# A change to a kernel

A Trainium2 kernel in raw Bass. Each change is traced through the code before it is run; then its result is given, and at the end why.

## The inputs

From the reference program:

~~~python
D_MODEL = 1024
BATCH = 1
SEQ = 512
DEPTH = 1
DEC_BATCH = 1
DEC_SEQ = 64
PAST_LEN = 128
CHUNK = 64
GLA_HEADS = 4
GLA_DK = D_MODEL // (2 * GLA_HEADS)
GLA_DV = D_MODEL // GLA_HEADS
GLA_RANK = 16
GLA_GATE_TAU = 16.0
DSA_HEADS = 8
DSA_KV_HEADS = 2
DSA_HEAD_DIM = 64
IDX_HEADS = 4
IDX_DIM = 64
IDX_SCALE = (IDX_HEADS * IDX_DIM) ** -0.5
TOPK_MAX = 256
QUERY_BLOCK = 128
FFN_DIM = 2816
CONV_W = 3
EPS = 1e-6
IN_SIZES = (GLA_HEADS * GLA_DK, GLA_HEADS * GLA_DK, GLA_HEADS * GLA_DV, GLA_RANK, GLA_HEADS * GLA_DV,
            DSA_HEADS * DSA_HEAD_DIM, DSA_KV_HEADS * DSA_HEAD_DIM, DSA_KV_HEADS * DSA_HEAD_DIM,
            IDX_HEADS * IDX_DIM, IDX_DIM, IDX_HEADS, 2 * D_MODEL)
D_IN = sum(IN_SIZES)
kernel_name = 'gla_dsa_convffn_stream_step'
_drawn_inputs = setup_inputs
def setup_inputs(seed: int = 0) -> dict:
    key = jax.random.key(seed)
    ks = jax.random.split(key, 24)
    nrm = jax.random.normal
    f32 = jnp.float32
    G, hd = DSA_KV_HEADS, DSA_HEAD_DIM
    def gain(k, n):
        return 1.0 + 0.02 * nrm(k, (DEPTH, n), f32)
    return {
        'x_prompt': nrm(ks[0], (BATCH, SEQ, D_MODEL), f32),
        'x_sample': nrm(ks[1], (DEC_BATCH, DEC_SEQ, D_MODEL), f32),
        'cache_k': nrm(ks[2], (DEPTH, DEC_BATCH, PAST_LEN, G, hd), f32),
        'cache_v': nrm(ks[3], (DEPTH, DEC_BATCH, PAST_LEN, G, hd), f32),
        'cache_k_idx': nrm(ks[4], (DEPTH, DEC_BATCH, PAST_LEN, IDX_DIM), f32),
        'state_gla': nrm(ks[5], (DEPTH, DEC_BATCH, GLA_HEADS, GLA_DK, GLA_DV), f32),
        'state_ffn_conv': nrm(ks[6], (DEPTH, DEC_BATCH, CONV_W - 1, 2 * FFN_DIM), f32),
        'attn_pre_norm': gain(ks[7], D_MODEL),
        'w_in': nrm(ks[8], (DEPTH, D_MODEL, D_IN), f32) * D_MODEL ** -0.5,
        'w_gla_gate_up': nrm(ks[9], (DEPTH, GLA_RANK, GLA_HEADS * GLA_DK), f32) * GLA_RANK ** -0.5,
        'b_gla_gate': 0.1 * nrm(ks[10], (DEPTH, GLA_HEADS * GLA_DK), f32),
        'gla_head_norm': gain(ks[11], GLA_DV),
        'w_branch_gla': nrm(ks[12], (DEPTH, GLA_HEADS * GLA_DV, D_MODEL), f32) * (GLA_HEADS * GLA_DV) ** -0.5,
        'w_branch_dsa': nrm(ks[13], (DEPTH, DSA_HEADS * hd, D_MODEL), f32) * (DSA_HEADS * hd) ** -0.5,
        'w_out': nrm(ks[14], (DEPTH, D_MODEL, D_MODEL), f32) * D_MODEL ** -0.5,
        'attn_post_norm': gain(ks[15], D_MODEL),
        'ffn_pre_norm': gain(ks[16], D_MODEL),
        'w_up': nrm(ks[17], (DEPTH, D_MODEL, 2 * FFN_DIM), f32) * D_MODEL ** -0.5,
        'conv_w': nrm(ks[18], (DEPTH, CONV_W, 2 * FFN_DIM), f32) * CONV_W ** -0.5,
        'conv_b': 0.02 * nrm(ks[19], (DEPTH, 2 * FFN_DIM), f32),
        'w_down': nrm(ks[20], (DEPTH, FFN_DIM, D_MODEL), f32) * FFN_DIM ** -0.5,
        'ffn_post_norm': gain(ks[21], D_MODEL),
    }
def setup_inputs(seed=0):
    import zlib
    import numpy as np
    out = dict(_drawn_inputs(seed))
    spreads = {}
    factors = {'gla_head_norm': 3.579,
     'attn_post_norm': 3.464,
     'ffn_pre_norm': 2.861,
     'conv_b': 3.493,
     'ffn_post_norm': 4.74}
    for name, (base, spread) in spreads.items():
        noise = np.random.default_rng([zlib.crc32(name.encode()), seed]).standard_normal(out[name].shape)
        drawn = base * np.exp(spread * noise) if base else spread * noise
        out[name] = __import__('jax').numpy.asarray(drawn.astype(out[name].dtype))
    for name, factor in factors.items():
        out[name] = (out[name] * factor).astype(out[name].dtype)
    return out
~~~

## The kernel

This version passes the check below. Parts that the changes do not touch are left out, as marked.

~~~python
from contextlib import ExitStack
import concourse.bass as bass
from concourse import mybir
F32 = mybir.dt.float32
F32R = mybir.dt.float32r
U32 = mybir.dt.uint32
ACT = mybir.ActivationFunctionType
ALU = mybir.AluOpType
P = 128
D = 1024
KD = D // P
SEQ = 512
DEC = 64
PAST = 128
T = DEC + SEQ
HALF = T // 2
CHUNK = 64
GH, DK, DV = 4, 128, 256
RANK = 16
TAU = 16.0
QH, KVH, HD = 8, 2, 64
IH, ID = 4, 64
IDX_SCALE = (IH * ID) ** -0.5
# ... lines 24 to 30 left out
(O_GQ, O_GK, O_GV, O_LOW, O_GR, O_AQ, O_AK, O_AV, O_IQ, O_IK, O_IW, O_GATE) = [
    sum(IN_SIZES[:i]) for i in range(len(IN_SIZES))]
TILES = 5
# ... lines 34 to 39 left out
def tok(tt):
    return slice(0, P) if tt == 0 else slice(DEC + P * (tt - 1), DEC + P * tt)
def prompt(tt, first):
    return slice(first + P * (tt - 1), first + P * tt)
def rows(tt):
    return DEC if tt == 0 else P
def keys(tt):
    return slice(0, PAST + DEC) if tt == 0 else slice(PAST + DEC, PAST + DEC + P * tt)
def width(tt):
    return PAST + DEC if tt == 0 else P * tt
# ... lines 50 to 105 left out
        for tt in range(TILES):
# ... lines 107 to 117 left out
IDX_TILES = [0, 2, 3, 4]
ATT_TILES = [1, 0, 2, 3, 4]
NATT = len(ATT_TILES) * QH
GLA_STEPS = [(s, t) for t in range(TILES) for s in "ab"]
AT_IDX, AT_ATT = 5, 13
ATT_ROOM = 1800
ATT_SLOTS = [n for n, s in enumerate(SLOTS) if n >= AT_ATT and s.kind != "z"][:NATT + 4]
AT_GLA = ATT_SLOTS[-1] + 1
AT_NORM = AT_GLA + len(GLA_STEPS) + 2
def plan_aux():
    aux = {}
# ... lines 129 to 136 stand in the diff
        put(AT_GLA + i + (i > 0), ("gla", i))
    put(0, ("coef", 0))
# ... lines 139 to 147 stand in the diff
    while n < len(rounds):
        if SLOTS[s - 1].kind != "z":
            room += 1000 if s < AT_IDX + len(IDX_TILES) else 1600 if s < AT_ATT else ATT_ROOM
# ... lines 151 to 185 left out
def layer_kernel(nc, A, O):
# ... lines 187 to 189 left out
    with ExitStack() as ctx:
        base = (nc.sbuf_base + 63) // 64 * 64
        def at(name, shape, dtype, offset):
            size = 4
            for d in shape[1:]:
                size *= d
            assert base + offset + size <= nc.sbuf_usable_end, name
            return nc.alloc_sbuf_tensor_at(name, shape, dtype, offset=base + offset)
        def sem(name):
            return ctx.enter_context(nc.semaphore(name))
        ps = ctx.enter_context(nc.psum_tensor("ps", [P, 8, 512], F32))
# ... lines 201 to 206 left out
        ident = at("ident", [P, P], F32, o)
        ones = at("ones", [P, P], F32, o + 512)
# ... lines 209 to 213 left out
        iws = at("iws", [P, TILES, IH], F32, o + 7200)
# ... lines 215 to 219 left out
        qk = at("qk", [P, 2 * GH, T], F32, o + 20480)
        gq, gk, got = qk[:, 0:GH, :], qk[:, GH:2 * GH, :], qk
        gates_in = at("gates_in", [P, 4, T], F32, o + 20480)
# ... lines 223 to 243 stand in the diff
        o3 = o2 + 28928
        score = [at(f"score{i}", [P, width(tt)], F32, o3 + off)
                 for i, (tt, off) in enumerate(zip(IDX_TILES, (0, 768, 1792, 3328)))]
        bias0 = at("bias0", [P, P], F32, o3 + 5376)
        lg = at("lg", [P, 3, 512], F32, o3 + 5888)
# ... lines 249 to 285 left out
        negmax, rowsum, rinv = small[:, 24:27], small[:, 28:32], small[:, 32:34]
# ... lines 287 to 289 left out
        ebl_tile = small[:, 96:96 + GH * TILES].rearrange("p (h t) -> p h t", h=GH)
        col_gate, col_hn = cols[:, 88:92], cols[:, 92:94]
        cw0, cw1, cw2, cbias = cols[:, 0:44], cols[:, 44:88], cols[:, 96:140], cols[:, 140:184]
# ... lines 293 to 299 stand in the diff
        consts_ready = sem("consts_ready")
        coefs_turned, coefs_ready = sem("coefs_turned"), sem("coefs_ready")
        stats_primed = sem("stats_primed")
# ... lines 303 to 308 stand in the diff
        logits_done, masked, probs_ready = sem("logits_done"), sem("masked"), sem("probs_ready")
# ... lines 310 to 313 left out
        gla_a, gla_b = sem("gla_scores_done"), sem("gla_tile_done")
# ... lines 315 to 322 stand in the diff
        merged, mhi_ready, mlo_ready = sem("merged"), sem("mhi_ready"), sem("mlo_ready")
# ... lines 324 to 337 left out
        out_ready, stored, y_stored = sem("out_ready"), sem("stored"), sem("y_stored")
        w_in, w_up, w_down = A["w_in"][0], A["w_up"][0], A["w_down"][0]
        def cols_of(w, c0, n, k0=0, k=KD):
            return w[k0 * P:(k0 + k) * P, c0:c0 + n].rearrange("(k p) c -> p k c", p=P)
# ... lines 342 to 345 left out
        def panel_loads(p):
            kind, i = PANELS[p]
            slot = raw[:, p % 2, :]
            def dst(k, n):
# ... lines 350 to 358 stand in the diff
                         cols_of(w_in, O_AQ + (2 * i + b + 4 * half) * HD, HD)) for b in range(2) for half in range(2)]
# ... lines 360 to 412 left out
        def _(sp):
# ... lines 414 to 424 left out
            for p in range(UP0 + 2):
# ... lines 426 to 429 left out
                if p == 1:
                    ck, cv = A["cache_k"][0, 0], A["cache_v"][0, 0]
                    sp.dma_start(cache[:, 0, :], ck.rearrange("s g d -> s (g d)")).then_inc(cache_loaded, 16)
# ... lines 433 to 441 stand in the diff
                    sp.wait_ge(lo_ready, UP0 + j - 1)
                    for d, s in up_loads(j, up_slot(r)):
                        sp.dma_start(d, s).then_inc(raw_loaded[up_slot(r)], 16)
            for p in range(DOWN0, NP):
                load(p)
            sp.wait_ge(x1_saved, 16 * TILES)
            sp.wait_ge(h_ready, plain_rows_done(KF // 2 - 1, 1, 1))
# ... lines 449 to 462 left out
        def _(pool):
            chain = [0]
            def link(ins):
                chain[0] += 1
                ins.then_inc(pool_chain, 1)
                pool.wait_ge(pool_chain, chain[0])
# ... lines 469 to 480 left out
            nc.gpsimd.memset(ones[:, :], 1.0).then_inc(consts_ready, 1)
            link(nc.gpsimd.memset(cmask[:, :, :], 1.0))
            nc.gpsimd.affine_select(out=cmask[:, :, :], in_=cmask[:, :, :], compare_op=ALU.is_ge, fill=0.0, base=0,
# ... lines 484 to 506 stand in the diff
                    pool.wait_ge(unit_free[slot.unit % 2], slot.unit // 2 + 1)
                    dst = silu_dram[slot.i] if slot.kind == "gr" else gate_dram[slot.i + (8 if slot.kind == "gb" else 0)]
# ... lines 509 to 514 stand in the diff
                            pool.wait_ge(o_ready, len(ATT_TILES))
                            nc.gpsimd.memset(scm[:, :, :], 0.0).then_inc(pads_zero, 1)
                            nc.gpsimd.memset(krem_t[:, :, :], 0.0).then_inc(pads_zero, 1)
                            pool.wait_ge(decay_used, 3 * GH)
# ... lines 519 to 625 left out
        def _(act):
            chain = [0]
            def link(ins):
                chain[0] += 1
                ins.then_inc(act_chain, 1)
                act.wait_ge(act_chain, chain[0])
# ... lines 632 to 645 left out
            def square(tt):
                act.wait_ge(x_loaded[tt], 16)
                nc.scalar.activation(junk[0:rows(tt), :], x_tok[0:rows(tt), tt, :], ACT.Square,
                                     accum_out=ssq[0:rows(tt), tt:tt + 1]).then_inc(sumsq_ready, 1)
# ... lines 650 to 668 left out
            split(1)
# ... lines 670 to 678 stand in the diff
                src = ps[:, pair:pair + 2, 0:HALF]
                free = unit_free[u % 2]
                act.wait_ge(unit_done, u + 1)
                if slot.kind == "aq":
                    nc.scalar.activation(feat(aqt[:, i, :]), src, ACT.Copy).then_inc(free, 1)
                elif slot.kind == "iq":
                    nc.scalar.activation(feat(iqt[:, i, :]), src, ACT.Copy).then_inc(free, 1)
                elif slot.kind == "gq":
                    nc.scalar.activation(feat(gq[:, i, :]), src, ACT.Copy, scale=DK ** -0.5).then_inc(free, 1)
# ... lines 688 to 694 left out
                elif slot.kind == "z":
                    if i >= 1:
                        act.wait_ge(decay_used, 3 * i)
                    nc.scalar.activation(feat(tmp[:, 0, :]), src, ACT.Identity, bias=col_gate[:, i:i + 1]).then_inc(free, 1)
                else:
                    n = {"gr": 0, "ga": 8, "gb": 16}[slot.kind] + i
                    if n >= 2:
# ... lines 702 to 707 stand in the diff
                    nc.scalar.activation(cols[:, 0:94], ps[:, 7, 0:94], ACT.Copy)
# ... lines 709 to 723 stand in the diff
                    if n >= 1:
                        act.wait_ge(scored, n)
# ... lines 726 to 736 stand in the diff
# ... lines 737 to 742 left out
# ... lines 743 to 748 stand in the diff
                        tt = ATT_TILES[t]
                        act.wait_ge(o_turned, t + 1)
                        k = rows(tt)
                        nc.scalar.activation(aqt[:, :, tok(tt).start:tok(tt).start + k],
                                             ps[:, 4 + (n + 1) % 2, :].rearrange("p (b c) -> p b c", b=4)[:, :, 0:k], ACT.Copy).then_inc(o_ready, 1)
                elif op == "soft":
                    z, a, b = tmp[:, 0, :], tmp[:, 1, :], tmp[:, 2, :]
                    act.wait_ge(unit_free[Z_UNIT[n] % 2], Z_UNIT[n] // 2 + 1)
# ... lines 757 to 759 left out
                elif op == "decay":
                    z, a, b = tmp[:, 0, :], tmp[:, 1, :], tmp[:, 2, :]
                    act.wait_ge(diff_ready, n + 1)
                    nc.scalar.activation(b, b, ACT.Exp, scale=1.0 / TAU).then_inc(decay_exp, 1)
                    nc.scalar.activation(z, a, ACT.Exp, scale=1.0 / TAU).then_inc(decay_exp, 1)
# ... lines 765 to 767 left out
                    nc.scalar.activation(a, a, ACT.Exp, scale=-1.0 / TAU).then_inc(decay_exp, 1)
                elif op == "gla":
# ... lines 770 to 776 stand in the diff
                    else:
                        act.wait_ge(gla_b, tt + 1)
                        k = rows(tt)
# ... lines 780 to 782 left out
                elif op == "square":
# ... lines 784 to 790 stand in the diff
                        act.wait_ge(head_out, n)
                    nc.scalar.activation(feat(tmp[:, 2, :]), ps[:, 4:6, 0:HALF], ACT.Sqrt, scale=1.0 / DV, bias=eps)\
                        .then_inc(head_root, 1)
                elif op == "gsplit":
                    act.wait_ge(head_out, n + 1)
                    nc.scalar.activation(ghi[:, 2 * n:2 * n + 2, :], got[:, 2 * n:2 * n + 2, :], ACT.Copy).then_inc(ghi_ready, 1)
                elif op == "dsplit":
                    act.wait_ge(stored, 16 * 6)
# ... lines 799 to 823 left out
            def row_squares(job, t, jk, y):
# ... lines 825 to 833 left out
                nc.scalar.activation(jk[0:k, 0:512], src, ACT.Square,
                                     accum_out=wsq[0:k, 2 * tt + job.n:2 * tt + job.n + 1]).then_inc(wide_squared, 1)
                act.wait_ge(wide_squared, i)
            def row_root(tt, n, base):
                act.wait_ge(first_half, base + tt + 1)
                k = rows(tt)
                nc.scalar.activation(wsum[0:k, tt:tt + 1], wsq[0:k, 2 * tt + n:2 * tt + n + 1], ACT.Sqrt, scale=1.0 / D,
                                     bias=wfirst[0:k, tt:tt + 1]).then_inc(yroot_ready, 1)
# ... lines 842 to 943 left out
            def up_pair(i):
# ... lines 945 to 950 left out
                first_tap(i, 1, 0, False)
            act.wait_ge(x1_saved, 16 * TILES)
            act.wait_ge(xn2_ready, TILES)
            act.wait_ge(pads_zero, 12)
            token_hi(0)
            token_hi(1)
            plain_rows(0, 0, 0)
# ... lines 958 to 1011 left out
        def _(dve):
            chain = [0]
            def link(ins):
                chain[0] += 1
                ins.then_inc(dve_chain, 1)
                dve.wait_ge(dve_chain, chain[0])
# ... lines 1018 to 1051 left out
            rest(TILES - 1)
# ... lines 1053 to 1069 stand in the diff
                    sc = score[n]
                    dve.wait_ge(relu_ready, 4 * n + 1)
                    link(nc.vector.tensor_scalar(sc[:, :], relus[:, 0, 0:w], iws[:, tt, 0:1], None, ALU.mult))
# ... lines 1073 to 1089 left out
                elif op == "att":
                    if n < NATT:
                        tt = ATT_TILES[n // QH]
                        w = width(tt)
# ... lines 1094 to 1100 stand in the diff
                                                       scale=-HD ** -0.5, scalar=3.0e38, op0=ALU.add, op1=ALU.min,
                                                       accum_out=negmax[:, n % 3:n % 3 + 1]).then_inc(masked, 1)
                    m = n - 3
                    if 0 <= m < NATT:
                        h = m % QH
                        dve.wait_ge(probs_ready, m + 1)
                        link(nc.vector.reciprocal(rinv[:, m % 2:m % 2 + 1], rowsum[:, m % 4:m % 4 + 1]))
                        dve.wait_ge(pv_done, m + 1)
                        if m >= QH and h == 0:
                            dve.wait_ge(o_turned, m // QH)
# ... lines 1111 to 1116 stand in the diff
                    link(nc.vector.scalar_tensor_tensor(out=z, in0=z, scalar=0.0, in1=a, op0=ALU.min, op1=ALU.subtract))
                    link(nc.vector.tensor_tensor_scan(a, restart[:, :], z, 0.0, ALU.mult, ALU.add))
                    ac = a.rearrange("p (n c) -> p n c", c=CHUNK)
                    nc.vector.tensor_tensor(b.rearrange("p (n c) -> p n c", c=CHUNK),
                                            ac[:, :, CHUNK - 1:CHUNK].to_broadcast([P, NCH, CHUNK]), ac, ALU.subtract).then_inc(diff_ready, 1)
                elif op == "apply":
# ... lines 1123 to 1126 left out
                    nc.vector.tensor_tensor(gq[:, n, :], gq[:, n, :], z, ALU.mult).then_inc(decay_used, 1)
                    dve.wait_ge(decay_exp, 3 * n + 3)
                    nc.vector.tensor_tensor(gk[:, n, :], gk[:, n, :], a, ALU.mult).then_inc(decay_used, 1)
                elif op == "gla":
                    step, tt = GLA_STEPS[n]
                    if step == "a":
                        if tt == 0:
                            dve.wait_ge(decay_exp, 3 * GH)
# ... lines 1135 to 1141 stand in the diff
                        dve.wait_ge(gla_b, tt + 1)
# ... lines 1143 to 1148 stand in the diff
                    link(nc.vector.reciprocal(rs, rs))
# ... lines 1150 to 1155 left out
                    ins.then_inc(head_out, 1)
# ... lines 1157 to 1365 left out
            link(nc.vector.tensor_tensor(t1, b12, b11, ALU.subtract))
            nc.vector.tensor_tensor(t2, b22, t1, ALU.subtract).then_inc(t_made, 2)
            nc.vector.tensor_tensor(t3, b22, b12, ALU.subtract).then_inc(t_made, 1)
            dve.wait_ge(t_made, 2)
            nc.vector.tensor_tensor(t4, b21, t2, ALU.subtract).then_inc(t_made, 1)
            dve.wait_ge(pads_zero, 12)
            conv(0, 0, 0)
            plain_split(1, 0)
            conv(0, 0, 1)
            gated(0, 0)
# ... lines 1376 to 1422 left out
        def _(pe):
# ... lines 1424 to 1473 left out
            def main(slot):
# ... lines 1475 to 1479 left out
                if starts:
                    unit_waits(pe, u)
# ... lines 1482 to 1487 stand in the diff
                elif slot.kind == "gv":
# ... lines 1489 to 1506 left out
            def aux(op, n):
                if op == "coef":
# ... lines 1509 to 1511 left out
                    pe.transpose(ps[:, 7, 184:272], coef_rows[0:88, 2, :], ident[0:88, 0:88]).then_inc(coefs_turned, 1)
                elif op == "keyt":
                    pe.wait_ge(coefs_ready, 1)
                    pe.wait_ge(consts_ready, 4)
                    pe.wait_ge(kv_copied, TILES)
# ... lines 1517 to 1559 stand in the diff
                        if m >= 1:
# ... lines 1561 to 1565 left out
                    if 0 <= m < NATT:
# ... lines 1567 to 1569 left out
                            pe.wait_ge(o_scaled, m)
# ... lines 1571 to 1579 stand in the diff
                    m = n - 4
                    if m >= 0 and m % QH == QH - 1:
# ... lines 1582 to 1585 left out
                elif op == "gla":
                    step, tt = GLA_STEPS[n]
                    stream = 0 if tt == 0 else 1
                    if step == "a":
# ... lines 1590 to 1604 left out
                                                start=True, stop=True)
# ... lines 1606 to 1612 stand in the diff
                        pe.wait_ge(sc_masked, tt + 1)
                        for h in range(GH):
# ... lines 1615 to 1621 left out
                elif op == "norm":
                    pe.wait_ge(sq_ready, n + 1)
                    if n == 0:
                        pe.wait_ge(state_ready, TILES)
# ... lines 1626 to 1634 stand in the diff
                for op, n in AUX.get(s, []):
                    aux(op, n)
            pe.wait_ge(glo_ready, GH)
# ... lines 1638 to 1779 left out
def kernel(**inputs):
# ... lines 1781 to 1784 left out
    arrays, A, O = {}, {}, {}
    for name in _INS:
        a = np.ascontiguousarray(inputs[name])
        arrays[f"in_{name}"] = a
        A[name] = nc.dram_tensor(f"in_{name}", a.shape, F32, kind="ExternalInput").ap()
    for name, shape in _OUTS:
        O[name] = nc.dram_tensor(f"out_{name}", shape, F32, kind="ExternalOutput").ap()
# ... lines 1792 to 1794 left out
~~~

## The check

Each version is built for the chip and then run in the instruction-level simulator with its race detector on. The run must end, and the outputs must be finite and agree with the reference within bounds. A version can fail by a data race, a semaphore race, a deadlock, NaN or inf, wrong values, a read of memory that it has not written, or a refusal by the build. The simulator fills memory that was never written with NaN and refuses most reads of bytes that still belong to an earlier tile. The race detector takes semaphore waits and drains, with what follows from them, as order. Queue order serves between TensorE's matmuls and transposes, except in the row-tile case below; on another engine it does not order a compute instruction's write after an earlier compute instruction's read, whatever the distance. It also counts as data races, when nothing orders them, two engines on one PSUM bank and 32-partition quadrant, reads included; two matmuls from different row tiles of one tiling mode into one bank and quadrant; and two Pool instructions in which different Q7 cores both read or both write the same 16 partitions, the cores being counted from each operand's start partition. A wait on an engine's compute instruction covers its earlier compute instructions. Most reads of SBUF or PSUM bytes last written under another tensor's name are refused, padding included.

## Change 1, to the kernel above

~~~diff
--- before.py
+++ after.py
@@ -129,8 +129,13 @@
     def put(s, op):
         aux.setdefault(s, []).append(op)
     put(2, ("keyt", 0))
+    put(AT_IDX - 1, ("isplit", 0))
     for i in range(len(IDX_TILES)):
+        if i + 1 < len(IDX_TILES):
+            put(AT_IDX + i, ("isplit", i + 1))
         put(AT_IDX + i, ("idx", i))
+    put(ATT_SLOTS[NATT] + 1, ("past", 0))
+    put(AT_ATT - 1, ("qsplit", 0))
     for n, s in enumerate(ATT_SLOTS):
         put(s, ("att", n))
     for i in range(len(GLA_STEPS)):
@@ -139,9 +144,9 @@
     put(AT_NORM, ("dsplit", 0))
     for h in range(GH):
         put(AT_NORM + 4 * h, ("square", h))
-        put(AT_NORM + 4 * h + 1, ("norm", h))
-        put(AT_NORM + 4 * h + 2, ("scale", h))
-        put(AT_NORM + 4 * h + 4, ("gsplit", h))
+        put(AT_NORM + 4 * h + 2, ("norm", h))
+        put(AT_NORM + 4 * h + 3, ("scale", h))
+        put(AT_NORM + 4 * h + 5, ("gsplit", h))
     rounds = [(i, r) for i, tt in enumerate(IDX_TILES) for r in range((TOPK_S if tt == 0 else TOPK_P) // 8)]
     s = AT_IDX + 1
     n, room = 0, 0
@@ -223,21 +228,25 @@
         gpost = at("gpost", [P, D], F32, o + 20480 + 9216)
         gffn = at("gffn", [P, D], F32, o + 20480 + 9216 + 4096)
         o1 = o + 38912
-        iz = at("iz", [P, 2, PAST + T], F32, o1)
+        izr = at("izr", [P, 2, PAST + T], F32R, o1)
         iqt = at("iqt", [P, 2, T], F32, o1 + 5632)
         krem = at("krem", [P, GH, T], F32, o1)
-        kz = at("kz", [P, 2, PAST + T], F32, o1 + 10240)
-        kvi = at("kvi", [P, TILES, 404], F32, o1 + 15872)
+        k_hi = at("k_hi", [P, KVH, PAST + T], F32R, o1 + 10240)
+        k_idx = at("k_idx", [P, TILES, 256], F32, o1 + 15872)
+        q_split = at("q_split", [P, QH, P], F32R, o1 + 15872)
+        v_low = at("v_low", [P, TILES, 148], F32, o1 + 15872 + 5120)
         cache = at("cache", [P, 3, P], F32, o1 + 23968)
-        glow = at("glow", [P, T], F32, o1 + 25504)
-        wgu = at("wgu", [P, GH * DK], F32, o1 + 27808)
+        glow = at("glow", [P, T], F32R, o1 + 25504)
+        wgu = at("wgu", [P, GH * DK], F32R, o1 + 27808)
         glo = at("glo", [P, KD, T], F32R, o1)
         dhi = at("dhi", [P, 4, T], F32R, o1 + 18432)
         x_re = at("x_re", [P, TILES, D], F32, o1)
         o2 = o1 + 29856
         aqt = at("aqt", [P, 4, T], F32, o2)
         state = at("state", [P, 2, GH, DV], F32, o2 + 9216)
+        k_lo = at("k_lo", [P, KVH, PAST + T], F32R, o2 + 9216)
         tmp = at("tmp", [P, 3, T], F32, o2 + 17408)
+        wgu_in = at("wgu_in", [P, GH * DK], F32, o2 + 17408)
         stage = at("stage", [P, 2, T], F32, o2 + 24320)
         gpre = at("gpre", [P, D], F32, o2 + 24320)
         junk = at("junk", [P, D], F32, o2 + 17408)
@@ -293,7 +302,8 @@
         cstate = cols[:, 184:272]
         x_loaded = [sem(f"x_loaded{tt}") for tt in range(TILES)]
         gpre_loaded, coefs_loaded, cache_loaded = sem("gpre_loaded"), sem("coefs_loaded"), sem("cache_loaded")
-        state_loaded = sem("state_loaded")
+        wgu_loaded, past_loaded = sem("wgu_loaded"), sem("past_loaded")
+        gates_hi, gates_split = sem("gates_hi"), sem("gates_split")
         raw_loaded = [sem("raw_loaded0"), sem("raw_loaded1")]
         hi_ready, lo_ready, panel_used = sem("hi_ready"), sem("lo_ready"), sem("panel_used")
         act_chain, dve_chain, pool_chain = sem("act_chain"), sem("dve_chain"), sem("pool_chain")
@@ -303,6 +313,7 @@
         sumsq_ready, root_ready, xn_ready = sem("sumsq_ready"), sem("root_ready"), sem("xn_ready")
         x_turned, xhi_ready, xlo_ready = sem("x_turned"), sem("xhi_ready"), sem("xlo_ready")
         kv_done, kv_copied, keys_turned, keys_ready = sem("kv_done"), sem("kv_copied"), sem("keys_turned"), sem("keys_ready")
+        keys_hi, q_hi_ready, q_ready = sem("keys_hi"), sem("q_hi_ready"), sem("q_ready")
         unit_done, unit_free = sem("unit_done"), [sem("unit_free0"), sem("unit_free1")]
         tanh_ready, stage_saved = sem("tanh_ready"), [sem("stage_saved0"), sem("stage_saved1")]
         dots_done, relu_ready, scored = sem("dots_done"), sem("relu_ready"), sem("scored")
@@ -315,8 +326,8 @@
         k_scaled, q_scaled = sem("k_scaled"), sem("q_scaled")
         pads_zero, krem_ready, sc_masked, state_ready, got_copied = (
             sem("pads_zero"), sem("krem_ready"), sem("sc_masked"), sem("state_ready"), sem("got_copied"))
-        sq_ready, norm_summed, head_root, head_out = (
-            sem("sq_ready"), sem("norm_summed"), sem("head_root"), sem("head_out"))
+        sq_made, sq_ready, norm_summed, head_root, head_out = (
+            sem("sq_made"), sem("sq_ready"), sem("norm_summed"), sem("head_root"), sem("head_out"))
         silu_loaded, ghi_ready, glo_ready, dhi_ready, dlo_ready = (
             sem("silu_loaded"), sem("ghi_ready"), sem("glo_ready"), sem("dhi_ready"), sem("dlo_ready"))
         gates_loaded = [sem("gates_loaded0"), sem("gates_loaded1")]
@@ -350,9 +361,10 @@
                 return slot[:, 0:k * n].rearrange("p (k n) -> p k n", k=k)
             if kind == "kv":
                 d = dst(4, 340)
-                return [(d[:, :, 0:256], cols_of(w_in, O_AK, 256, 4 * i, 4)),
-                        (d[:, :, 256:324], cols_of(w_in, O_IK, ID + IH, 4 * i, 4)),
-                        (d[:, :, 324:340], cols_of(w_in, O_LOW, RANK, 4 * i, 4))]
+                return [(d[:, :, 0:128], cols_of(w_in, O_AK, KVH * HD, 4 * i, 4)),
+                        (d[:, :, 128:196], cols_of(w_in, O_IK, ID + IH, 4 * i, 4)),
+                        (d[:, :, 196:212], cols_of(w_in, O_LOW, RANK, 4 * i, 4)),
+                        (d[:, :, 212:340], cols_of(w_in, O_AV, KVH * HD, 4 * i, 4))]
             if kind == "aq":
                 d = dst(KD, 256)
                 return [(d[:, :, b * 128 + half * 64:b * 128 + half * 64 + 64],
@@ -433,9 +445,8 @@
                     sp.dma_start(cache[:, 1, :], cv.rearrange("s g d -> s (g d)")).then_inc(cache_loaded, 16)
                     for half in range(2):
                         sp.dma_start(cache[:, 2, half * 64:half * 64 + 64], A["cache_k_idx"][0, 0]).then_inc(cache_loaded, 16)
-                    sp.wait_ge(pads_zero, 1)
-                    sp.dma_start(wgu[0:RANK, :], A["w_gla_gate_up"][0]).then_inc(state_loaded, 16)
-                    sp.dma_start(state[:, 0, :, :], A["state_gla"][0, 0].rearrange("h d v -> d h v")).then_inc(state_loaded, 16)
+                    sp.wait_ge(xlo_ready, 2 * TILES)
+                    sp.dma_start(wgu_in[0:RANK, :], A["w_gla_gate_up"][0]).then_inc(wgu_loaded, 16)
             with sp.Fori(1, KF // 2) as i:
                 for r in range(2):
                     j = 2 * i + r
@@ -484,23 +495,20 @@
                                     pattern=[[0, GH], [1, P]], channel_multiplier=-1).then_inc(consts_ready, 1)
             link(nc.gpsimd.memset(restart[:, :], 1.0))
             nc.gpsimd.memset(restart[:, :].rearrange("p (n c) -> p n c", c=CHUNK)[:, :, 0:1], 0.0).then_inc(consts_ready, 1)
-            nc.gpsimd.memset(wgu[:, :], 0.0).then_inc(pads_zero, 1)
-            nc.gpsimd.memset(glow[:, :], 0.0).then_inc(pads_zero, 1)
-            nc.gpsimd.memset(kz[:, :, :], 0.0).then_inc(pads_zero, 1)
-            nc.gpsimd.memset(iz[:, :, :], 0.0).then_inc(pads_zero, 1)
-            nc.gpsimd.memset(state[:, 1, :, :], 0.0).then_inc(pads_zero, 1)
+            nc.gpsimd.memset(wgu[:, :].bitcast(F32), 0.0).then_inc(pads_zero, 1)
+            nc.gpsimd.memset(glow[:, :].bitcast(F32), 0.0).then_inc(pads_zero, 1)
             pool.wait_ge(coefs_turned, 1)
             link(nc.gpsimd.memset(bias0[:, :], 0.0))
             nc.gpsimd.memset(bias0[0:CHUNK, CHUNK:P], -BIG).then_inc(pads_zero, 1)
             pool.wait_ge(kv_copied, TILES)
             kp, vp, ip = (O[n][0, 0].rearrange("(t p) g d -> p t (g d)", p=P) if n != "kidx_p" else
                           O[n][0, 0].rearrange("(t p) d -> p t d", p=P) for n in ("k_p", "v_p", "kidx_p"))
-            pool.dma_start(kp, kvi[:, 1:TILES, 0:128]).then_inc(stored, 16)
-            pool.dma_start(vp, kvi[:, 1:TILES, 128:256]).then_inc(stored, 16)
-            pool.dma_start(ip, kvi[:, 1:TILES, 256:320]).then_inc(stored, 16)
-            pool.dma_start(O["k_s"][0, 0].rearrange("s g d -> s (g d)"), kvi[0:DEC, 0, 0:128]).then_inc(stored, 16)
-            pool.dma_start(O["v_s"][0, 0].rearrange("s g d -> s (g d)"), kvi[0:DEC, 0, 128:256]).then_inc(stored, 16)
-            pool.dma_start(O["kidx_s"][0, 0], kvi[0:DEC, 0, 256:320]).then_inc(stored, 16)
+            pool.dma_start(kp, k_idx[:, 1:TILES, 0:128]).then_inc(stored, 16)
+            pool.dma_start(ip, k_idx[:, 1:TILES, 128:192]).then_inc(stored, 16)
+            pool.dma_start(O["k_s"][0, 0].rearrange("s g d -> s (g d)"), k_idx[0:DEC, 0, 0:128]).then_inc(stored, 16)
+            pool.dma_start(O["kidx_s"][0, 0], k_idx[0:DEC, 0, 128:192]).then_inc(stored, 16)
+            pool.dma_start(vp, v_low[:, 1:TILES, 20:148]).then_inc(stored, 16)
+            pool.dma_start(O["v_s"][0, 0].rearrange("s g d -> s (g d)"), v_low[0:DEC, 0, 20:148]).then_inc(stored, 16)
             staged = 0
             for s, slot in enumerate(SLOTS):
                 if slot.kind in ("gr", "ga", "gb") and slot.ends:
@@ -509,6 +517,10 @@
                     pool.dma_start(dst, stage[:, staged % 2, :]).then_inc(stage_saved[staged % 2], 16)
                     staged += 1
                 for op, n in AUX.get(s, []):
+                    if op == "past":
+                        pool.wait_ge(logits_done, NATT)
+                        pool.dma_start(state[:, 0, :, :], A["state_gla"][0, 0].rearrange("h d v -> d h v")).then_inc(past_loaded, 16)
+                        nc.gpsimd.memset(state[:, 1, :, :], 0.0).then_inc(pads_zero, 1)
                     if op == "gla":
                         step, tt = GLA_STEPS[n]
                         if n == 0:
@@ -670,9 +682,9 @@
             split(2)
             for tt in range(TILES):
                 act.wait_ge(kv_done, tt + 1)
-                nc.scalar.activation(kvi[:, tt, 0:320], ps[:, tt, 0:320], ACT.Copy)
-                nc.scalar.activation(kvi[:, tt, 320:384], ps[:, tt, 256:320], ACT.Copy)
-                nc.scalar.activation(kvi[:, tt, 384:404], ps[:, tt, 320:340], ACT.Copy).then_inc(kv_copied, 1)
+                nc.scalar.activation(k_idx[:, tt, 0:192], ps[:, tt, 0:192], ACT.Copy)
+                nc.scalar.activation(k_idx[:, tt, 192:256], ps[:, tt, 128:192], ACT.Copy)
+                nc.scalar.activation(v_low[:, tt, :], ps[:, tt, 192:340], ACT.Copy).then_inc(kv_copied, 1)
             def copy_unit(slot):
                 u, i = slot.unit, slot.i
                 pair = 2 * (u % 2)
@@ -702,6 +714,18 @@
                         act.wait_ge(stage_saved[n % 2], 16 * (n // 2))
                     nc.scalar.activation(feat(stage[:, n % 2, :]), src, ACT.Tanh, scale=0.5)\
                         .then_inc(tanh_ready if slot.kind == "gr" else free, 1)
+            def query_hi(t, g):
+                tt = ATT_TILES[t]
+                k = rows(tt)
+                c = slice(tok(tt).start, tok(tt).start + k)
+                if t == 0:
+                    act.wait_ge(unit_free[0], 3)
+                    act.wait_ge(unit_free[1], 3)
+                    act.wait_ge(dots_done, len(IDX_TILES))
+                else:
+                    act.wait_ge(logits_done, QH * t - 4 + 4 * g)
+                half = slice(64 * g, 64 * g + 64)
+                nc.scalar.activation(q_split[half, 4 * g:4 * g + 4, 0:k], aqt[half, :, c], ACT.Copy).then_inc(q_hi_ready, 1)
             def aux(op, n):
                 if op == "coef":
                     act.wait_ge(coefs_turned, 1)
@@ -709,15 +733,36 @@
                     nc.scalar.activation(cols[:, 96:272], ps[:, 7, 96:272], ACT.Copy).then_inc(coefs_ready, 1)
                 elif op == "keyt":
                     act.wait_ge(keys_turned, 1)
-                    act.wait_ge(pads_zero, 4)
-                    for g in range(2):
+                    act.wait_ge(pads_zero, 2)
+                    nc.scalar.activation(izr[:, 0, PAST + DEC:], ps[:, 6, :], ACT.Copy)
+                    nc.scalar.activation(izr[:, 0, 0:PAST + DEC], ps[:, 7, PAST + DEC:2 * (PAST + DEC)], ACT.Copy)
+                    for r in (slice(0, RANK), slice(32, 32 + RANK)):
+                        nc.scalar.activation(glow[r, DEC:T], ps[0:RANK, 4, :], ACT.Copy)
+                        nc.scalar.activation(glow[r, 0:DEC], ps[0:RANK, 7, 384:448], ACT.Copy)
+                    act.wait_ge(wgu_loaded, 16)
+                    nc.scalar.activation(wgu[0:RANK, :], wgu_in[0:RANK, :], ACT.Copy)
+                    nc.scalar.activation(wgu[64:64 + RANK, :], wgu_in[0:RANK, :], ACT.Copy).then_inc(gates_hi, 1)
+                    for g in range(KVH):
                         r = slice(64 * g, 64 * g + 64)
-                        nc.scalar.activation(kz[r, g, PAST + DEC:], ps[r, 5, :], ACT.Copy)
-                        nc.scalar.activation(iz[r, g, PAST + DEC:], ps[r, 6, :], ACT.Copy)
-                        nc.scalar.activation(kz[r, g, 0:PAST + DEC], ps[r, 7, 0:PAST + DEC], ACT.Copy)
-                        nc.scalar.activation(iz[r, g, 0:PAST + DEC], ps[r, 7, PAST + DEC:2 * (PAST + DEC)], ACT.Copy)
-                    nc.scalar.activation(glow[0:RANK, DEC:T], ps[0:RANK, 4, :], ACT.Copy)
-                    nc.scalar.activation(glow[0:RANK, 0:DEC], ps[0:RANK, 7, 384:448], ACT.Copy).then_inc(keys_ready, 1)
+                        for half in (slice(0, 64), slice(64, 128)):
+                            nc.scalar.activation(k_hi[half, g, PAST + DEC:], ps[r, 5, :], ACT.Copy)
+                            ins = nc.scalar.activation(k_hi[half, g, 0:PAST + DEC], ps[r, 7, 0:PAST + DEC], ACT.Copy)
+                    ins.then_inc(keys_hi, 1)
+                elif op == "isplit":
+                    c = tok(IDX_TILES[n])
+                    if n == 0:
+                        act.wait_ge(unit_free[0], 1)
+                        act.wait_ge(unit_free[1], 1)
+                        act.wait_ge(stored, 16 * 6)
+                        act.wait_ge(keys_hi, 1)
+                    if n >= 2:
+                        act.wait_ge(dots_done, n - 1)
+                    f = IH * (n % 2)
+                    nc.scalar.activation(q_split[0:64, f:f + IH:2, :], iqt[0:64, :, c], ACT.Copy)
+                    nc.scalar.activation(q_split[64:128, f + 1:f + IH:2, :], iqt[64:128, :, c], ACT.Copy).then_inc(q_hi_ready, 1)
+                elif op == "qsplit":
+                    query_hi(n, 0)
+                    query_hi(n, 1)
                 elif op == "idx":
                     w = width(IDX_TILES[n])
                     act.wait_ge(dots_done, n + 1)
@@ -726,11 +771,6 @@
                     for h in range(IH):
                         nc.scalar.activation(relus[:, h, 0:w], ps[:, 4 + h, 0:w], ACT.Relu).then_inc(relu_ready, 1)
                 elif op == "att":
-                    if n < NATT:
-                        w = width(ATT_TILES[n // QH])
-                        act.wait_ge(masked, n + 1)
-                        nc.scalar.activation(lg[:, n % 3, 0:w], lg[:, n % 3, 0:w], ACT.Exp, bias=negmax[:, n % 3:n % 3 + 1],
-                                             scale=-1.0, accum_out=rowsum[:, n % 4:n % 4 + 1]).then_inc(probs_ready, 1)
                     m = n - 2
                     if 0 <= m < NATT:
                         tt = ATT_TILES[m // QH]
@@ -743,6 +783,13 @@
                         else:
                             ins = nc.scalar.activation(pt[:, m % 2, 0:P * tt], ps[:, 6, 0:P * tt], ACT.Copy)
                         ins.then_inc(pt_ready, 1)
+                    if n < NATT:
+                        w = width(ATT_TILES[n // QH])
+                        act.wait_ge(masked, n + 1)
+                        nc.scalar.activation(lg[:, n % 3, 0:w], lg[:, n % 3, 0:w], ACT.Exp, bias=negmax[:, n % 3:n % 3 + 1],
+                                             scale=-1.0, accum_out=rowsum[:, n % 4:n % 4 + 1]).then_inc(probs_ready, 1)
+                    if n % 4 == 3 and n + 5 < NATT:
+                        query_hi(n // QH + 1, n % QH // 4)
                     m = n - 4
                     if m >= 0 and m % QH == QH - 1:
                         t = m // QH
@@ -770,7 +817,7 @@
                     step, tt = GLA_STEPS[n]
                     if step == "a":
                         act.wait_ge(gla_a, tt + 1)
-                        act.wait_ge(pads_zero, 8)
+                        act.wait_ge(pads_zero, 6)
                         k = rows(tt)
                         nc.scalar.activation(krem_t[0:k, :, :], ps[0:k, 4, :].rearrange("p (h d) -> p h d", h=GH), ACT.Copy)\
                             .then_inc(krem_ready, 1)
@@ -784,7 +831,7 @@
                     if n >= 1:
                         act.wait_ge(norm_summed, n)
                     act.wait_ge(got_copied, TILES)
-                    nc.scalar.activation(tmp[:, 0:2, :], got[:, 2 * n:2 * n + 2, :], ACT.Square).then_inc(sq_ready, 1)
+                    nc.scalar.activation(tmp[:, 0:2, :], got[:, 2 * n:2 * n + 2, :], ACT.Square).then_inc(sq_made, 1)
                 elif op == "norm":
                     act.wait_ge(norm_summed, n + 1)
                     if n >= 1:
@@ -1053,17 +1100,54 @@
             split(1)
             split(2)
             dve.wait_ge(kv_copied, TILES)
-            link(nc.vector.tensor_scalar(iws[:, :, :], kvi[:, :, 384:388], IDX_SCALE, None, ALU.mult))
+            link(nc.vector.tensor_scalar(iws[:, :, :], v_low[:, :, 0:IH], IDX_SCALE, None, ALU.mult))
             def gla_update(stream, tt):
                 for h in range(GH):
                     ins = nc.vector.scalar_tensor_tensor(
                         out=state[:, stream, h, :], in0=state[:, stream, h, :], scalar=ebl_tile[:, h, tt:tt + 1],
                         in1=ps[:, 4 + h // 2, 256 * (h % 2):256 * (h % 2) + 256], op0=ALU.mult, op1=ALU.add)
                 ins.then_inc(state_ready, 1)
+            def query_lo(t, g):
+                tt = ATT_TILES[t]
+                k = rows(tt)
+                c = slice(tok(tt).start, tok(tt).start + k)
+                dve.wait_ge(q_hi_ready, len(IDX_TILES) + 2 * t + g + 1)
+                half, other = slice(64 * g, 64 * g + 64), slice(64 - 64 * g, 128 - 64 * g)
+                heads = slice(4 * g, 4 * g + 4)
+                nc.vector.tensor_tensor(q_split[other, heads, 0:k], aqt[half, :, c], q_split[half, heads, 0:k].bitcast(F32), ALU.subtract)\
+                    .then_inc(q_ready, 1)
             def aux(op, n):
                 if op == "coef":
                     dve.wait_ge(coefs_ready, 1)
                     link(nc.vector.tensor_scalar(gnh, col_hn, 0.5, None, ALU.mult))
+                elif op == "keyt":
+                    dve.wait_ge(gates_hi, 1)
+                    nc.vector.tensor_tensor(wgu[32:32 + RANK, :], wgu_in[0:RANK, :], wgu[0:RANK, :].bitcast(F32), ALU.subtract)
+                    nc.vector.tensor_tensor(glow[64:64 + RANK, DEC:T], ps[0:RANK, 4, :], glow[0:RANK, DEC:T].bitcast(F32), ALU.subtract)
+                    nc.vector.tensor_tensor(glow[64:64 + RANK, 0:DEC], ps[0:RANK, 7, 384:448], glow[0:RANK, 0:DEC].bitcast(F32), ALU.subtract)\
+                        .then_inc(gates_split, 1)
+                    dve.wait_ge(keys_hi, 1)
+                    nc.vector.tensor_tensor(izr[:, 1, PAST + DEC:], ps[:, 6, :], izr[:, 0, PAST + DEC:].bitcast(F32), ALU.subtract)
+                    nc.vector.tensor_tensor(izr[:, 1, 0:PAST + DEC], ps[:, 7, PAST + DEC:2 * (PAST + DEC)],
+                                            izr[:, 0, 0:PAST + DEC].bitcast(F32), ALU.subtract)
+                    for g in range(KVH):
+                        r = slice(64 * g, 64 * g + 64)
+                        for half in (slice(0, 64), slice(64, 128)):
+                            nc.vector.tensor_tensor(k_lo[half, g, PAST + DEC:], ps[r, 5, :], k_hi[r, g, PAST + DEC:].bitcast(F32), ALU.subtract)
+                            ins = nc.vector.tensor_tensor(k_lo[half, g, 0:PAST + DEC], ps[r, 7, 0:PAST + DEC],
+                                                          k_hi[r, g, 0:PAST + DEC].bitcast(F32), ALU.subtract)
+                    ins.then_inc(keys_ready, 1)
+                elif op == "isplit":
+                    c = tok(IDX_TILES[n])
+                    f = IH * (n % 2)
+                    dve.wait_ge(q_hi_ready, n + 1)
+                    nc.vector.tensor_tensor(q_split[64:128, f:f + IH:2, :], iqt[0:64, :, c],
+                                            q_split[0:64, f:f + IH:2, :].bitcast(F32), ALU.subtract)
+                    nc.vector.tensor_tensor(q_split[0:64, f + 1:f + IH:2, :], iqt[64:128, :, c],
+                                            q_split[64:128, f + 1:f + IH:2, :].bitcast(F32), ALU.subtract).then_inc(q_ready, 1)
+                elif op == "qsplit":
+                    query_lo(n, 0)
+                    query_lo(n, 1)
                 elif op == "idx":
                     tt = IDX_TILES[n]
                     w = width(tt)
@@ -1094,7 +1178,7 @@
                         bias = bias0 if tt == 1 else score[IDX_TILES.index(tt)]
                         dve.wait_ge(logits_done, n + 1)
                         if n == 0:
-                            dve.wait_ge(pads_zero, 6)
+                            dve.wait_ge(pads_zero, 3)
                         if n >= 3:
                             dve.wait_ge(probs_turned, n - 2)
                         nc.vector.tensor_tensor_reduce(out=lg[:, n % 3, 0:w], in0=ps[:, 4 + n % 2, 0:w], in1=bias[:, 0:w],
@@ -1111,6 +1195,8 @@
                         g = h // (QH // KVH)
                         nc.vector.tensor_scalar(otok[:, HD * h:HD * h + HD], ps[:, 7, HD * g:HD * g + HD],
                                                 rinv[:, m % 2:m % 2 + 1], None, ALU.mult).then_inc(o_scaled, 1)
+                    if n % 4 == 3 and n + 5 < NATT:
+                        query_lo(n // QH + 1, n % QH // 4)
                 elif op == "scan":
                     z, a, b = tmp[:, 0, :], tmp[:, 1, :], tmp[:, 2, :]
                     dve.wait_ge(soft_ready, n + 1)
@@ -1135,7 +1221,7 @@
                             nc.vector.tensor_copy(ebl_tile[:, :, 0:1], ebl[:, :, 0:1])
                             link(nc.vector.tensor_tensor(ebl_tile[:, :, 1:TILES], ebl[:, :, 1:NCH:2], ebl[:, :, 2:NCH:2], ALU.mult))
                         dve.wait_ge(gla_a, tt + 1)
-                        dve.wait_ge(pads_zero, 8)
+                        dve.wait_ge(pads_zero, 6)
                         nc.vector.copy_predicated(scm[:, :, :], cmask[:, :, :].bitcast(U32),
                                                   ps[:, 5, :].rearrange("p (h c) -> p h c", h=GH)).then_inc(sc_masked, 1)
                     else:
@@ -1143,6 +1229,9 @@
                         if tt >= 2:
                             dve.wait_ge(state_ready, tt)
                         gla_update(0 if tt == 0 else 1, tt)
+                elif op == "square":
+                    dve.wait_ge(sq_made, n + 1)
+                    nc.vector.tensor_tensor(tmp[:, 0, :], tmp[:, 0, :], tmp[:, 1, :], ALU.add).then_inc(sq_ready, 1)
                 elif op == "scale":
                     rs = tmp[:, 2, :]
                     dve.wait_ge(head_root, n + 1)
@@ -1482,6 +1571,8 @@
                     if u < 2:
                         pe.wait_ge(kv_copied, 2 * u + 2)
                 if slot.kind == "z":
+                    if slot.i == 0:
+                        pe.wait_ge(gates_split, 1)
                     for j in range(2):
                         ins = pe.matmul(ps[:, pair + j, 0:HALF], wgu[:, P * slot.i:P * slot.i + P],
                                         glow[:, HALF * j:HALF * j + HALF], start=True, stop=True)
@@ -1517,43 +1608,45 @@
                     pe.wait_ge(cache_loaded, 16 * 4)
                     for tt in range(1, TILES):
                         c = slice(P * (tt - 1), P * tt)
-                        pe.transpose(ps[:, 5, c], kvi[:, tt, 0:128], ident[:, :])
-                        pe.transpose(ps[:, 6, c], kvi[:, tt, 256:384], ident[:, :])
-                        pe.transpose(ps[0:RANK, 4, c], kvi[:, tt, 388:404], ident[:, :])
+                        pe.transpose(ps[:, 5, c], k_idx[:, tt, 0:128], ident[:, :])
+                        pe.transpose(ps[:, 6, c], k_idx[:, tt, 128:256], ident[:, :])
+                        pe.transpose(ps[0:RANK, 4, c], v_low[:, tt, 4:20], ident[:, :])
                     i64 = ident[0:DEC, 0:DEC]
                     pe.transpose(ps[:, 7, 0:128], cache[:, 0, :], ident[:, :])
-                    pe.transpose(ps[:, 7, 128:192], kvi[0:DEC, 0, 0:128], i64)
+                    pe.transpose(ps[:, 7, 128:192], k_idx[0:DEC, 0, 0:128], i64)
                     pe.transpose(ps[:, 7, 192:320], cache[:, 2, :], ident[:, :])
-                    pe.transpose(ps[:, 7, 320:384], kvi[0:DEC, 0, 256:384], i64)
-                    pe.transpose(ps[0:RANK, 7, 384:448], kvi[0:DEC, 0, 388:404], i64).then_inc(keys_turned, 1)
+                    pe.transpose(ps[:, 7, 320:384], k_idx[0:DEC, 0, 128:256], i64)
+                    pe.transpose(ps[0:RANK, 7, 384:448], v_low[0:DEC, 0, 4:20], i64).then_inc(keys_turned, 1)
                 elif op == "idx":
                     tt = IDX_TILES[n]
                     w = width(tt)
                     if n == 0:
                         pe.wait_ge(keys_ready, 1)
-                        pe.wait_ge(unit_free[0], 1)
-                        pe.wait_ge(unit_free[1], 1)
                     else:
                         pe.wait_ge(relu_ready, 4 * n)
+                    pe.wait_ge(q_ready, n + 1)
                     for h in range(IH):
-                        ins = pe.matmul(ps[:, 4 + h, 0:w], iqt[:, h // 2, tok(tt)], iz[:, h % 2, keys(tt)], start=True, stop=True)
+                        q = q_split[:, IH * (n % 2) + h, :]
+                        pe.matmul(ps[:, 4 + h, 0:w], q, izr[:, 0, keys(tt)], start=True, stop=False)
+                        ins = pe.matmul(ps[:, 4 + h, 0:w], q, izr[:, 1, keys(tt)], start=False, stop=True)
                     ins.then_inc(dots_done, 1)
                 elif op == "att":
                     if n < NATT:
                         tt = ATT_TILES[n // QH]
                         w = width(tt)
                         h = n % QH
+                        if h % 4 == 0:
+                            pe.wait_ge(q_ready, len(IDX_TILES) + n // 4 + 1)
                         if n == 0:
-                            pe.wait_ge(unit_free[0], 3)
-                            pe.wait_ge(unit_free[1], 3)
                             pe.wait_ge(relu_ready, 4 * len(IDX_TILES))
                             pe.wait_ge(scored, len(IDX_TILES))
                         if n >= 2:
                             pe.wait_ge(masked, n - 1)
                         if n >= 12 and (n - 5) % QH == QH - 1:
                             pe.wait_ge(o_ready, (n - 5) // QH + 1)
-                        pe.matmul(ps[:, 4 + n % 2, 0:w], aqt[:, h % 4, tok(tt)], kz[:, h // 4, keys(tt)],
-                                  start=True, stop=True).then_inc(logits_done, 1)
+                        pe.matmul(ps[:, 4 + n % 2, 0:w], q_split[:, h, :], k_hi[:, h // 4, keys(tt)], start=True, stop=False)
+                        pe.matmul(ps[:, 4 + n % 2, 0:w], q_split[:, h, :], k_lo[:, h // 4, keys(tt)], start=False, stop=True)\
+                            .then_inc(logits_done, 1)
                     m = n - 2
                     if 0 <= m < NATT:
                         pe.wait_ge(probs_ready, m + 1)
@@ -1571,9 +1664,9 @@
                         blocks = key_blocks(tt)
                         for i, (c, k) in enumerate(blocks):
                             if tt == 0:
-                                val = cache[:, 1, :] if i == 0 else kvi[0:DEC, 0, 128:256]
+                                val = cache[:, 1, :] if i == 0 else v_low[0:DEC, 0, 20:148]
                             else:
-                                val = kvi[:, i + 1, 128:256]
+                                val = v_low[:, i + 1, 20:148]
                             ins = pe.matmul(ps[:, 7, 0:128], pt[0:k, m % 2, P * i:P * i + P], val,
                                             start=(i == 0), stop=(i == len(blocks) - 1))
                         ins.then_inc(pv_done, 1)
@@ -1606,7 +1699,7 @@
                         ins.then_inc(gla_a, 1)
                     else:
                         if tt == 0:
-                            pe.wait_ge(state_loaded, 32)
+                            pe.wait_ge(past_loaded, 16)
                         else:
                             pe.wait_ge(got_copied, tt)
                             pe.wait_ge(q_scaled, 2 * tt)
@@ -1626,9 +1719,7 @@
                     else:
                         pe.wait_ge(head_root, n)
                     for j in range(2):
-                        for d in range(2):
-                            ins = pe.matmul(ps[:, 4 + j, 0:HALF], ones[:, :], tmp[:, d, HALF * j:HALF * j + HALF],
-                                            start=(d == 0), stop=(d == 1))
+                        ins = pe.matmul(ps[:, 4 + j, 0:HALF], ones[:, :], tmp[:, 0, HALF * j:HALF * j + HALF], start=True, stop=True)
                     ins.then_inc(norm_summed, 1)
             for s, slot in enumerate(SLOTS):
                 main(slot)
~~~

### Trace

1. Hunks in order.
- `plan_aux`: adds `isplit`, `past` and `qsplit`, and moves `norm`, `scale` and `gsplit` one slot later.
- Allocations: `izr`, `k_hi`, `k_lo` and `q_split` replace `iz` and `kz`. `k_idx` and `v_low` replace `kvi`. `glow` and `wgu` become F32R, and `wgu_in` lies over `tmp` and `junk`.
- Semaphores: adds `wgu_loaded`, `past_loaded`, `gates_hi`, `gates_split`, `keys_hi`, `q_hi_ready`, `q_ready`, `sq_made`.
- kv panel: columns reordered to K 0:128, index 128:196, low 196:212, V 212:340.
- SP: loads `wgu_in` after `xlo_ready`; the state load moves to Pool.
- Pool: drops the `kz` and `iz` memsets, moves the state one, and adds op `past`.
- ACT: new copies, `query_hi`, a new `keyt`, `isplit` and `qsplit`; Exp now follows the `pt` copy.
- DVE: `query_lo`, new `keyt`, `isplit`, `qsplit` and `square`.
- PE: z waits on `gates_split`, idx and att take two matmuls each, the norm takes one.

2. Space from o1: `izr` 0..5632, `iqt` 5632..10240, `k_hi` 10240..15872, `k_idx` 15872..20992, `q_split` 15872..19968, `v_low` 20992..23952, `cache` 23968..25504, `glow` to 27808, `wgu` to 29856. From o2: `aqt` 0..9216, `state` 9216..17408, `k_lo` 9216..14848, `tmp` 17408..24320, `wgu_in` 17408..19456. The overlaps are `q_split` on `k_idx`, `k_lo` on `state`, and `wgu_in` on `tmp`/`junk`.

3. Does `q_split` overwrite live `k_idx`? ACT `isplit` 0 waits `stored` 16*6, which is all six Pool DMAs, and `keys_hi`, which follows `keys_turned`. Both kinds of reader are finished.

4. Does `k_lo` collide with `state`? Pool loads state after `pool.wait_ge(logits_done, NATT)`, that is 40, the last reader of `k_lo`. The memset of `state[:, 1]` sits behind the same wait.

5. Does `wgu_in` collide with `tmp`? z matmul 0 waits `gates_split`, set after DVE has read `wgu_in`, and ACT writes `tmp` only after `unit_done`. The DMA into it follows `xlo_ready` 10, which lies downstream of the squares that write `junk`. The producers of `xlo_ready` are left out.

6. kv columns: `v_low` takes ps 192:340, so iw (192:196) is `v_low` 0:4, low (196:212) is 4:20, and V is 20:148. `iws` reads 0:IH, the transposes read 4:20, and the values read 20:148. All agree. `k_idx` 192:256 duplicates ps 128:192, so the transposed bank 6 has the index key in both halves.

7. Products: an even index head has hi in `q_split[0:64]` and lo in 64:128; `izr[:, 0]` and `izr[:, 1]` hold the same key in both halves, so the two matmuls sum (hi+lo)(hi+lo). Attention is alike, with `k_hi` written to both halves. Gates: rows 0, 32, 64 of `glow` are hi, hi, lo against `wgu` hi, lo, hi. The remaining rows are zeroed by memsets covered by `pads_zero` 2.

8. `q_split` reuse: at n=3, `query_hi(1, 0)` waits `logits_done` 8-4=4, so heads 0..3 of tile 0 are consumed. At n=7 it waits 8, and at n=31 it is `query_hi(4, 1)` waiting 32. n=35 is excluded since 40 < 40 is false. `q_hi_ready` runs 4+2t+g+1 and PE's `q_ready` at n=4 is 6; counts agree. For tt=0 only 64 columns are rewritten, but the other 64 hold tile 1's queries, so nothing unwritten is read.

9. Does ACT wait on itself in `query_hi(0, 0)`? It needs `unit_free` 3 at slot 12, which its own copies supply. `SLOTS` is left out, so whether unit 5 is copied by then is not shown.

10. ACT and DVE in `keyt`: can they touch one PSUM bank together? ACT signals at `nc.scalar.activation(wgu[64:64 + RANK, :], ...).then_inc(gates_hi, 1)`. It then goes straight into `for g in range(KVH)` with no wait. At g=0, r = 0:64, it issues `nc.scalar.activation(k_hi[half, g, 0:PAST + DEC], ps[r, 7, 0:PAST + DEC], ACT.Copy)`. That is bank 7, quadrants 0 and 1, columns 0:192, once for each destination half.

11. DVE after `dve.wait_ge(gates_hi, 1)` runs the `wgu` subtraction, the bank 4 subtraction, then `nc.vector.tensor_tensor(glow[64:64 + RANK, 0:DEC], ps[0:RANK, 7, 384:448], ...)`. That is bank 7, quadrant 0. Only afterwards does it reach `dve.wait_ge(keys_hi, 1)`.

12. Is there an edge either way? ACT's g loop waits for neither `gates_split` nor anything else from DVE. DVE's read needs only `gates_hi`, which precedes ACT's bank 7 reads. So DVE's read and ACT's two g=0 reads are unordered. Different columns do not help: the Trainium skill's PSUM page says two engines reading one bank and quadrant collide, ScalarE with VectorE included, whether or not the bytes differ. Bank 4 is safe, since ACT's reads of it precede `gates_hi`. Bank 7 is a data race.

13. The later `izr` and `k_lo` subtractions of DVE follow `keys_hi`, put on ACT's last `k_hi` copy. That closes banks 5, 6 and 7 for them. PE idx waits `keys_ready` and so follows both engines.

14. DVE operand legality: `query_lo` reads `aqt[half]` and `q_split[half]`, the same start quadrant. `k_lo` takes one PSUM and one SBUF input. `wgu_in` and `wgu` both start at 0. All are legal.

15. `pads_zero`: the printed increments were wgu, glow, kz, iz, state, bias0, scm, krem_t = 8; now they are 6. The waits 8 became 6, yet `act.wait_ge(pads_zero, 12)` and `dve.wait_ge(pads_zero, 12)` stay. If the hidden Pool lines add exactly 4, the total is 10 and both engines stall before the FFN. The hidden increments are not shown, so this is probable rather than proven, and it lies much later than `keyt`.

16. `square`: ACT writes `tmp[:, 0:2]`, DVE adds after `sq_made`, PE waits `sq_ready`, and ACT rewrites only after `norm_summed`. One matmul of the sum equals the two it replaces.

17. Ranking: the bank 7 conflict at `keyt` in slot 2 is unordered on every schedule and is met first; the possible stall on `pads_zero` 12 comes far later. The forecast is a data race through a PSUM bank conflict between ScalarE and VectorE.

Verdict before the run: it fails with a data race (chance of passing: 3 in 100).

### Result

The version failed with a data race.

~~~text
PsumBankConflict: PSUM bank conflict (core 0): DVE READ(ps) and the earlier Activation READ(ps) both use PSUM bank 7, partitions 0-31, and nothing orders them: the earlier instruction is Activation instruction #55 and engine DVE is only synchronized with Activation instructions through #51.
Prior Instruction I-839 : ACT Activation out=[dt.float32r@k_hi_72_set+90112:[[1408, 64], [1, 192]]] in=[dt.float32@ps_set+3584:[[4096, 64], [1, 192]], 0, 1, 0] func=ActivationFunctionType.Copy 
Current Instruction I-2116 : DVE TensorTensor out=[dt.float32r@glow_77_set+36864:[[576, 16], [1, 64]]] in=[dt.float32@ps_set+3968:[[4096, 16], [1, 64]], dt.float32@glow_77_set:[[576, 16], [1, 64]]] op=AluOpType.subtract  update:S[gates_split]++1
~~~

## Trying a fix

Steps 10 to 12 found this race: DVE I-2116 reads bank 7 into `glow`, ACT I-839 reads it into `k_hi`, and DVE is synchronized only through ACT #51, short of #55. The existing `keys_hi` wait must precede that DVE read. Step 15's slip needs both `pads_zero` 12 waits at 10.

~~~diff
--- before.py
+++ after.py
@@ -999,5 +999,5 @@
             act.wait_ge(x1_saved, 16 * TILES)
             act.wait_ge(xn2_ready, TILES)
-            act.wait_ge(pads_zero, 12)
+            act.wait_ge(pads_zero, 10)
             token_hi(0)
             token_hi(1)
@@ -1125,7 +1125,7 @@
                     nc.vector.tensor_tensor(wgu[32:32 + RANK, :], wgu_in[0:RANK, :], wgu[0:RANK, :].bitcast(F32), ALU.subtract)
                     nc.vector.tensor_tensor(glow[64:64 + RANK, DEC:T], ps[0:RANK, 4, :], glow[0:RANK, DEC:T].bitcast(F32), ALU.subtract)
+                    dve.wait_ge(keys_hi, 1)
                     nc.vector.tensor_tensor(glow[64:64 + RANK, 0:DEC], ps[0:RANK, 7, 384:448], glow[0:RANK, 0:DEC].bitcast(F32), ALU.subtract)\
                         .then_inc(gates_split, 1)
-                    dve.wait_ge(keys_hi, 1)
                     nc.vector.tensor_tensor(izr[:, 1, PAST + DEC:], ps[:, 6, :], izr[:, 0, PAST + DEC:].bitcast(F32), ALU.subtract)
                     nc.vector.tensor_tensor(izr[:, 1, 0:PAST + DEC], ps[:, 7, PAST + DEC:2 * (PAST + DEC)],
@@ -1458,5 +1458,5 @@
             dve.wait_ge(t_made, 2)
             nc.vector.tensor_tensor(t4, b21, t2, ALU.subtract).then_inc(t_made, 1)
-            dve.wait_ge(pads_zero, 12)
+            dve.wait_ge(pads_zero, 10)
             conv(0, 0, 0)
             plain_split(1, 0)
~~~

ACT's `k_hi` copies wait for nothing from DVE, so the earlier `keys_hi` wait orders all bank 7 reads without a new cycle. Two `pads_zero` increments were removed before the left-out ones, so 10 now stands for the former 12. The remaining risks are the slot of `qsplit` against unit 5, the shifted `gsplit` near the end of `SLOTS`, and a left-out reader of the reused bytes. Chance of passing: 77 in 100.

The patched version passed the check.

The run confirms the cure: the bank 7 reads are now ordered; the patched version was not run on a chip. The patch gives up overlap of the second `glow` subtraction with ACT's `k_hi` copies. "must precede that DVE read" is too strong: ACT could wait for `gates_split` before its loop. That step 15's slip "needs" 10 is a guess at left-out increments, and no run tested that hunk alone.

## Why change 1 failed

The rule is in the message and in the Trainium skill's PSUM page: two engines on one bank and quadrant need an order, reads and disjoint columns included. Before the change DVE read no PSUM in `keyt`, so nothing there could meet ACT's reads.

A chip can be harmed: the page measured ScalarE reads overlapping VectorE reads as giving `PSUM_COLLISION` and mostly wrong data. Whether these two would overlap in time was not run.

The trace in hindsight. The forecast was right. Steps 10 to 12 decided it, naming both reads, the bank and the missing edge; the message names the second of the two g=0 copies.

Step 2's "The overlaps are" holds only for the tensors that it lists: the printed offsets also put `krem` over `izr` and `iqt`, and `glo`, `dhi` and `x_re` in the same space.

Step 8 has one false label: "heads 0..3 of tile 0 are consumed". At n=3 the logits belong to `ATT_TILES[0]`, which is tile 1; its counts 4, 8, 32 and 6 hold.

Step 15 named a likely second fault: waits of 12 after the printed increments fell from 8 to 6. The patched version has both waits at 10. Its pass fits four hidden increments but does not prove exactly four, and the stall itself was not run.

Steps 5, 9 and 15 rested on left-out lines. The pass shows no fault at the places that steps 5 and 9 left open.

To carry over. When PSUM work is split between two engines, list every bank and quadrant that the signalling engine still reads or writes after its increment, and check that the other engine's reads and writes there are ordered against them, even where the columns differ.
